# A change to a kernel

A Trainium2 kernel in Tile. Each change is traced through the code before it is run; then its result is given, and at the end why.

## The inputs

From the reference program:

~~~python
D_MODEL = 1024
BATCH = 1
SEQ = 512
DEPTH = 2
HEAD_DIM = 64
GROUP_HEADS = 4
GROUP_WIDTH = GROUP_HEADS * HEAD_DIM
N_GROUPS = 4
MIX_WIDTH = N_GROUPS * GROUP_WIDTH
BLOCK = 128
NEG_INF = -1e30
FOX_H = GROUP_HEADS
FOX_BIAS_INIT = 3.0
MLA_H = GROUP_HEADS
MLA_Q_RANK = D_MODEL // 4
MLA_KV_RANK = D_MODEL // 8
MLA_NOPE = HEAD_DIM
MLA_ROPE = HEAD_DIM // 2
MLA_V = HEAD_DIM
ROPE_THETA = 10000.0
SB_H = GROUP_HEADS
SWA_H = GROUP_HEADS
SWA_KV_H = 2
WINDOW = 128
D_FF = ((8 * D_MODEL + 767) // 768) * 256
ALPHA = (2.0 * DEPTH) ** 0.25
BETA = (8.0 * DEPTH) ** -0.25
SPLIT_SIZES = (
    FOX_H * HEAD_DIM, FOX_H * HEAD_DIM, FOX_H * HEAD_DIM, FOX_H,
    MLA_Q_RANK, MLA_KV_RANK, MLA_ROPE,
    SB_H * HEAD_DIM, SB_H * HEAD_DIM, SB_H * HEAD_DIM,
    SWA_H * HEAD_DIM, SWA_KV_H * HEAD_DIM, SWA_KV_H * HEAD_DIM,
)
IN_WIDTH = sum(SPLIT_SIZES)
MIX_WIDTH_2 = D_MODEL
DA_WIDTH = MIX_WIDTH_2 // 2
SC_WIDTH = MIX_WIDTH_2 // 4
DA_HEAD_DIM = 64
Q_BLOCK = 128
def setup_inputs(seed=0):
    out = dict(first_inputs(seed))
    for name, value in second_inputs(seed + 1).items():
        if name != "x":
            out[name + "_2"] = value
    return out
def setup_inputs(seed=0):
    import zlib
    import numpy as np
    out = dict(_drawn_inputs(seed))
    spreads = {}
    factors = {'fox_b_f': 26.392,
     'mla_g_q': 8.0,
     'mla_g_kv': 4.183,
     'swa_sinks': 3.68,
     'mix_g': 2.832,
     'ffn1_norm_2': 4.28,
     'lam_k1_2': 5.857,
     'lam_k2_2': 8.0,
     'subln_gain_2': 20.45,
     'lru_conv_b_2': 13.626,
     'lru_ba_2': 170.939,
     'lru_bx_2': 64.0,
     'ffn2_norm_2': 6.345,
     'final_norm_2': 21.102,
     'mix_norm_2': 3.077,
     'lru_wa_2': 3.109}
    for name, (base, spread) in spreads.items():
        noise = np.random.default_rng([zlib.crc32(name.encode()), seed]).standard_normal(out[name].shape)
        drawn = base * np.exp(spread * noise) if base else spread * noise
        out[name] = __import__('jax').numpy.asarray(drawn.astype(out[name].dtype))
    for name, factor in factors.items():
        out[name] = (out[name] * factor).astype(out[name].dtype)
    return out
~~~

## The kernel

This version passes the check below. Parts that the changes do not touch are left out, as marked.

~~~python
import math
from contextlib import ExitStack
import numpy as np
import concourse.bass as bass
import concourse.tile as tile
from concourse import mybir
from concourse._compat import with_exitstack
F32 = mybir.dt.float32
F32R = mybir.dt.float32r
BF16 = mybir.dt.bfloat16
I32 = mybir.dt.int32
AF = mybir.ActivationFunctionType
ALU = mybir.AluOpType
AX = mybir.AxisListType
P = 128
S = 512
D = 1024
ND = D // P
NB = S // P
# ... lines 20 to 24 left out
HALF = S // 2
# ... lines 26 to 30 left out
def _constants():
# ... lines 32 to 44 left out
    cos, sin = np.cos(ang).T, np.sin(ang).T
# ... lines 46 to 69 left out
def model_kernel(ctx: ExitStack, tc: tile.TileContext, A: dict, out: bass.AP, n1=DEPTH, n2=DEPTH):
    nc = tc.nc
    V, T, SC, G = nc.vector, nc.tensor, nc.scalar, nc.gpsimd
    gp = ctx.enter_context(tc.tile_pool(name="gp", bufs=1))
    wp = ctx.enter_context(tc.tile_pool(name="wp", bufs=1))
    tp = ctx.enter_context(tc.tile_pool(name="tp", bufs=1))
    sp = ctx.enter_context(tc.tile_pool(name="sp", bufs=3))
    pp = ctx.enter_context(tc.tile_pool(name="pp", bufs=1, space=bass.MemoryType.PSUM))
    dp = ctx.enter_context(tc.tile_pool(name="dp", bufs=1, space=bass.MemoryType.DRAM))
    ctx.enter_context(tc.manual_schedule(engines={mybir.EngineType.PE}))
    banks = {"mm": [0, 1, 2, 3], "sc": [4, 5]}
    held = {}
    def in_turn(kind, name):
        i = next(i for i in banks[kind] if i not in held.values())
        banks[kind].remove(i)
        banks[kind].append(i)
# ... lines 86 to 92 stand in the diff
        for key in keys:
            del held[key]
    def mmt(name="mm"):
        return in_turn("mm", name)
    def sct(name="sc"):
        return in_turn("sc", name)
    def more_scores():
        assert not held and len(banks["mm"]) == 4
        banks["sc"] += banks["mm"][2:]
        del banks["mm"][2:]
    def more_sums(first):
        n = slice(0, 2) if first else slice(2, 4)
        banks["mm"] = banks["sc"][n] + banks["mm"]
        del banks["sc"][n]
    def ptt():
        return pp.tile([P, 512], F32, tag="pt", bufs=1, name="pt")
    def pvt(name="pv"):
        return pp.tile([P, 512], F32, tag="pv", bufs=1, name=name)
    def tmp(name="tmp"):
        return tp.tile([P, 512], F32, tag="tmp", bufs=6, name=name)
    pend = []
    def tick(us, run=False):
        for p in pend:
            p[0] -= us
        while run and pend and pend[0][0] <= 0:
            pend.pop(0)[1]()
# ... lines 119 to 124 stand in the diff
    gp.tile([P, 96], F32, name="lead")
    sp.tile([P, 40], F32, name="foot", bufs=1)
    X = gp.tile([P, ND, S], F32, name="X")
    XH = gp.tile([P, ND, S], F32R, name="XH")
    XL = gp.tile([P, ND, S], F32R, name="XL")
    SA = gp.tile([P, S], F32, name="SA")
    SQ = gp.tile([P, S], F32, name="SQ")
    BC = SA
    ident = gp.tile([P, P], F32, name="ident")
    nc.sync.dma_start(ident, A["c_ident"])
    def wchunk(w, r0, nkt, c0, ncol, split=True, parts=1, place=None):
        raw = wp.tile([P, 1056], F32, tag="raw", bufs=3, name="raw")
        rv = raw[:, :nkt * ncol].rearrange("p (k c) -> p k c", k=nkt)
        nc.sync.dma_start(rv, w[r0:r0 + nkt * P, c0:c0 + ncol].rearrange("(k p) c -> p k c", p=P))
        if not split:
            return rv
        hv, lv = place if place is not None else wsplit(nkt, ncol)
        if place is None:
            SC.copy(hv, rv)
        for i in range(0, nkt, nkt // parts):
            ks = slice(i, i + nkt // parts)
            if place is not None:
                SC.copy(hv[:, ks], rv[:, ks])
            V.tensor_sub(lv[:, ks], rv[:, ks], hv[:, ks].bitcast(F32))
        return hv, lv
# ... lines 150 to 154 left out
    def mm3(ps, wh, wl, xh, xl, start, stop, us):
        T.matmul(ps, wh, xh, start=start, stop=False)
        T.matmul(ps, wh, xl, start=False, stop=False)
        T.matmul(ps, wl, xh, start=False, stop=stop)
# ... lines 159 to 164 left out
    def split(hi, lo, src):
        SC.copy(hi, src)
        V.tensor_sub(lo, src, hi.bitcast(F32))
    def split_scaled(hi, lo, src, g):
        SC.activation(hi, src, AF.Copy, scale=g)
        V.scalar_tensor_tensor(lo, src, g, hi.bitcast(F32), op0=ALU.mult, op1=ALU.subtract)
    def rsqrt(ve, n, out=None):
        y = sp.tile([P, 8], F32, tag="ry", name="ry")
        sh = sp.tile([P, 8], I32, tag="rsh", name="rsh")
        q = sp.tile([P, 8], F32, tag="rq", name="rq")
        hv = sp.tile([P, 8], F32, tag="rhv", name="rhv")
        y, sh, q, hv = y[:, :n], sh[:, :n], q[:, :n], hv[:, :n]
        V.tensor_single_scalar(sh, ve.bitcast(I32), 1, op=ALU.arith_shift_right)
        V.tensor_scalar(y.bitcast(I32), sh, -1, 0x5F3759DF, op0=ALU.mult, op1=ALU.add)
        V.tensor_scalar(hv, ve, -0.5, None, op0=ALU.mult)
        for i in range(3):
            V.tensor_mul(q, y, y)
# ... lines 182 to 187 stand in the diff
    def const_col(v, i):
        c = cst[:, 32 * i:32 * i + 1]
        V.memset(c, v)
        return c
# ... lines 192 to 199 stand in the diff
        ps = pvt("wake")
        for i in range(11):
            T.matmul(ps, z[:, :P], z, start=True, stop=True)
    def turn_x(xin, hh):
        hs = slice(hh * HALF, (hh + 1) * HALF)
        xps = []
        for t in range(0, ND, 2):
            ps = (mmt("xT") if t < 4 else sct("xT")).rearrange("p (m s) -> p m s", m=2)
            for m in range(2):
                for b in range(2):
                    T.transpose(ps[:, m, b * P:(b + 1) * P],
                                xin[2 * hh + b][:, (t + m) * P:(t + m + 1) * P], ident)
            xps.append((t, ps))
        def parts(n, keep=True):
            for t, ps in xps[parts.done:parts.done + n]:
                SC.copy(XH[:, t:t + 2, hs], ps)
                V.tensor_sub(XL[:, t:t + 2, hs], ps, XH[:, t:t + 2, hs].bitcast(F32))
# ... lines 217 to 219 left out
        def copies():
            for t, ps in xps:
                SC.copy(X[:, t:t + 2, hs], ps)
# ... lines 223 to 226 left out
    for vi, vec in enumerate((VEC_A, VEC_B)):
# ... lines 228 to 232 left out
    def load_columns():
        for vi, vec in enumerate((VEC_A, VEC_B)):
            rows = sum(n for _, n in vec)
            vr = tp.tile([P, P], F32, tag="vr", bufs=2, name="vr")
            for name, n in vec:
                a = A[name]
# ... lines 239 to 242 left out
            def fn(vi=vi, vr=vr, rows=rows):
# ... lines 244 to 263 left out
    def rms_later(box, wait=4.8):
        def stats():
            st = pvt("st")
            tok_sums(st, 0, SQ, range(NB), mcol)
            ve = sp.tile([P, NB], F32, tag="ve", name="ve")
# ... lines 269 to 273 left out
            def bc():
                bp = ptt()
                for j in range(NB):
                    bcast(bp[:, j * P:(j + 1) * P], rt[:, j:j + 1])
                    tick(0.11)
                SC.copy(BC, bp)
            later(4.6, bc)
        later(wait, stats)
# ... lines 282 to 288 left out
    class Norm1:
# ... lines 290 to 294 left out
        def pair(self, q, ps):
            if q == 0:
                with tc.high_priority(offset=PRIO):
                    for t in range(2):
                        V.scalar_tensor_tensor(X[:, t], X[:, t], ALPHA, ps[t], op0=ALU.mult, op1=ALU.add)
                    V.tensor_add(SA, X[:, 0], X[:, 1])
                def stats():
                    st = pvt("st")
                    tok_sums(st, 0, SA, range(NB), qcol)
                    m0 = sp.tile([P, NB], F32, tag="m0", name="m0")
                    self.m0 = m0
                    def bc():
                        bp = sct()
                        for j in range(NB):
                            bcast(bp[:, j * P:(j + 1) * P], m0[:, j:j + 1])
                            tick(0.11)
                        with tc.high_priority(offset=PRIO):
                            for t in (2, 3, 0, 1, 4, 5, 6, 7):
                                if t < 2:
                                    V.tensor_sub(X[:, t], X[:, t], bp)
                                    self.square(t)
                                else:
                                    V.scalar_tensor_tensor(X[:, t], X[:, t], ALPHA, bp,
                                                           op0=ALU.mult, op1=ALU.subtract)
                                if t == 3 and self.then is not None:
                                    self.then()
                    with tc.high_priority(offset=PRIO):
                        V.tensor_copy(m0, st[:, :NB])
                    later(1.0, bc)
                later(2.0, stats)
# ... lines 325 to 330 left out
        def bank(self, hh, t0, bank):
            hs = slice(hh * HALF, (hh + 1) * HALF)
            bk = bank.rearrange("p (m s) -> p m s", m=2)
            with tc.high_priority(offset=PRIO):
                V.tensor_add(X[:, t0:t0 + 2, hs], X[:, t0:t0 + 2, hs], bk)
                s = tmp("sq").rearrange("p (m s) -> p m s", m=2)
                SC.activation(s, X[:, t0:t0 + 2, hs], AF.Square)
# ... lines 338 to 350 stand in the diff
                tok_sums(st, 2, SQ, (2 * hh, 2 * hh + 1), mcol)
                with tc.high_priority(offset=PRIO):
                    nm = sp.tile([P, 2], F32, tag="nmean", name="nmean")
                    V.scalar_tensor_tensor(nm, self.m0[:, 2 * hh:2 * hh + 2], 0.25, st[:, 0:2],
                                           op0=ALU.mult, op1=ALU.subtract)
                    ve = sp.tile([P, NB], F32, tag="ve", name="ve")
                    V.scalar_tensor_tensor(ve[:, :2], nm, -1.0, nm, op0=ALU.mult, op1=ALU.mult)
                    V.scalar_tensor_tensor(ve[:, :2], ve[:, :2], 1e-5, st[:, 2:4], op0=ALU.add, op1=ALU.add)
                    rn = sp.tile([P, 4], F32, tag="rn", name="rn")
                    rsqrt(ve[:, :2], 2, rn[:, 0:2])
                    V.tensor_mul(rn[:, 2:4], nm, rn[:, 0:2])
                def bc():
                    bp = sct()
                    for j in range(4):
                        bcast(bp[:, j * P:(j + 1) * P], rn[:, j:j + 1])
                        tick(0.11)
                    def tile_(t):
                        w = tmp("nw")[:, :HALF]
                        V.tensor_mul(w, X[:, t, hs], bp[:, :HALF])
                        V.tensor_add(w, w, bp[:, HALF:])
                        SC.activation(X[:, t, hs], w, AF.Identity, scale=self.g(t), bias=self.b(t))
                        if self.nxt is None:
                            SC.copy(XH[:, t, hs], X[:, t, hs])
                            G.tensor_sub(XL[:, t, hs], X[:, t, hs], XH[:, t, hs].bitcast(F32))
                        else:
                            split_scaled(XH[:, t, hs], XL[:, t, hs], X[:, t, hs], self.nxt(t))
                    for t in range(ND):
                        if self.pace and hh == 0:
                            later(0.75, lambda t=t: tile_(t), after=True)
                        else:
                            tile_(t)
                    if self.nxt is not None:
                        if hh == 0:
                            self.rest = squares
                        else:
                            later(0.0, squares)
                def squares():
                    for t in range(ND):
                        if t == 0:
                            SC.activation(SQ[:, hs], X[:, t, hs], AF.Square)
                        else:
# ... lines 392 to 399 stand in the diff
        for q in qs:
            pq = [mmt("o"), mmt("o")]
            for k0 in range(0, nkt, 4):
                n = min(4, nkt - k0)
                wh, wl = wchunk(w, k0 * P, n, q * 256, 256)
                for m in range(2):
                    c = slice(m * P, (m + 1) * P)
                    for k in range(n):
                        hi, lo = hview(k0 + k)
                        mm3(pq[m], wh[:, k, c], wl[:, k, c], hi, lo, k0 + k == 0, k0 + k == nkt - 1, MF)
            consume(q, pq)
    def out_halves(w, nkt, hview, consume, qs, bank=None, ahead=False):
        want = [(q, k0) for q in qs for k0 in range(0, nkt, 4)]
        got = {}
        if ahead:
            got = {(q, k0): wchunk(w, k0 * P, 4, q * 256, 256) for q, k0 in want}
            return lambda: halves(nkt, hview, consume, qs, bank, w, want, got)
        halves(nkt, hview, consume, qs, bank, w, want, got)
    def halves(nkt, hview, consume, qs, bank, w, want, got):
        for hh in range(2):
            hs = slice(hh * HALF, (hh + 1) * HALF)
            banks = {q: mmt("oh") for q in qs}
            order = want if hh == 0 else want[-4:] + want[:-4]
            if hh:
                got = {c: got[c] for c in want[-4:]}
            seen = {q: 0 for q in qs}
            for q, k0 in order:
                n = min(4, nkt - k0)
                if (q, k0) not in got:
                    got[q, k0] = wchunk(w, k0 * P, n, q * 256, 256)
                wh, wl = got[q, k0]
                for m in range(2):
                    c = slice(m * P, (m + 1) * P)
                    for k in range(n):
                        hi, lo = hview(k0 + k)
                        first = seen[q] == 0
                        seen[q] += 1
                        mm3(banks[q][:, m * HALF:(m + 1) * HALF], wh[:, k, c], wl[:, k, c], hi[:, hs], lo[:, hs],
                            first, seen[q] == 2 * nkt, MH)
                if bank is not None and seen[q] == 2 * nkt:
                    bank(hh, 2 * q, banks[q])
            flush()
            consume(hh, [(2 * q, banks[q]) for q in qs])
    def half_units(units, between=None):
        res = []
        for hh in range(2):
            if hh:
                flush()
                if between is not None:
                    between()
            hs = slice(hh * HALF, (hh + 1) * HALF)
            banks = [mmt("hg"), mmt("hg")]
            for k in range(ND):
                for u in range(2):
                    wh, wl = units[u][k // 4]
                    for m in range(2):
                        c = slice(m * P, (m + 1) * P)
                        mm3(banks[u][:, m * HALF:(m + 1) * HALF], wh[:, k % 4, c], wl[:, k % 4, c],
                            XH[:, k, hs], XL[:, k, hs], k == 0 and m == 0, k == ND - 1 and m == 1, MH)
            res.append(banks)
        return res
    def half_group(w0, c0, w1, c1):
        ch = []
        for k0 in (0, 4):
            ch.append((wchunk(w0, k0 * P, 4, c0, 256, parts=PARTS), wchunk(w1, k0 * P, 4, c1, 256, parts=PARTS)))
        return half_units(list(zip(*ch)))
    def g_unit(w, c0, evac, ncol=256, bank=mmt, ch=None, parts=1):
        if ch is None:
            ch = [wchunk(w, k0 * P, 4, c0, ncol, parts=parts) for k0 in (0, 4)]
        yield from g_chunks(ch, evac, ncol, bank)
    def g_chunks(ch, evac, ncol=256, bank=mmt):
        for m in range(ncol // P):
            ps = bank("u")
            hold("unit")
            c = slice(m * P, (m + 1) * P)
            for k in range(ND):
# ... lines 476 to 481 stand in the diff
    def g_unit_tok(w, c0, evac):
        ch = [wchunk(w, k0 * P, 4, c0, 256) for k0 in (0, 4)]
        for j in range(NB):
            ps = mmt("ut")[:, :256]
            hold("unit")
            js = slice(j * P, (j + 1) * P)
            for k in range(ND):
                wh, wl = ch[k // 4]
                T.matmul(ps, XH[:, k, js], wh[:, k % 4], start=(k == 0), stop=False)
                T.matmul(ps, XH[:, k, js], wl[:, k % 4], start=False, stop=False)
                T.matmul(ps, XL[:, k, js], wh[:, k % 4], start=False, stop=(k == ND - 1))
                tick(MH, True)
                if k == ND - 1:
                    let_go("unit")
# ... lines 496 to 500 left out
    class Fill:
        def __init__(self, gens):
            self.gens, self.done, self.last, self.credit = list(gens), 0, 1000, 0.0
        def pull(self, last=1000):
            while self.gens and self.done < last:
# ... lines 506 to 511 left out
        def fill(self, us):
            self.credit += us
            while self.credit > 0:
                c = self.pull(self.last)
# ... lines 516 to 522 left out
        def settle(self):
            while held:
                self.credit -= self.pull()
    def ffn(gate, up, down, box, first_half, tail, mid=None, res=None, ch=(None, None)):
        with tc.tile_pool(name="ffn", bufs=1) as fp:
# ... lines 528 to 546 left out
            for p in range(NPAIR):
                if p == 4 and mid is not None:
                    mid()
                if p == 0 and first_half:
                    if res is None:
                        res = half_group(gate, 0, up, 0)
                    if box is not None:
                        rms_later(box, 1.0)
                        drain(g_unit(gate, 256, lambda m, ps: gnext.append(ps), bank=sct))
                        flush()
                    for hh in range(2):
                        hs = slice(hh * HALF, (hh + 1) * HALF)
# ... lines 559 to 610 left out
    def layer1(l):
        w_in = A["w_in"][l]
        with tc.tile_pool(name="at1", bufs=1) as ap_:
            O = [ap_.tile([P, NB, 256], F32, tag=f"O{g}", name=f"O{g}") for g in range(4)]
# ... lines 615 to 620 left out
            fb = sp.tile([P, 4], F32, tag="fb", bufs=1, name="fb")
            G.dma_start(fb, A["fox_b_f"][l].partition_broadcast(P))
            fe = sp.tile([P, 4], F32, tag="fe", bufs=1, name="fe")
            G.dma_start(fe, A["c_gate"])
            G.dma_start(sink, A["swa_sinks"][l].partition_broadcast(P))
            def tables():
                nc.sync.dma_start(rope, A["c_rope"])
# ... lines 628 to 631 left out
                nc.sync.dma_start(sr.rearrange("p (h k) -> p h k", h=4), A["c_sel"])
                ar = [tmp("ar"), tmp("ar")]
                for hh in range(2):
                    nc.sync.dma_start(ar[hh].rearrange("p (h k) -> p h k", h=2), A["c_alibi"][:, 2 * hh:2 * hh + 2])
                V.tensor_mul(fb, fb, fe)
                V.tensor_reduce(bf, fb, axis=AX.X, op=ALU.add)
                V.tensor_scalar(nsink, sink, -1.0, None, op0=ALU.mult)
                V.tensor_copy(sel, sr.rearrange("p (h k) -> p h k", h=4))
                for hh in range(2):
                    V.tensor_copy(alibi[:, 2 * hh:2 * hh + 2], ar[hh].rearrange("p (h k) -> p h k", h=2))
            xin = [O[j].rearrange("p i c -> p (i c)") for j in range(NB)]
# ... lines 643 to 666 stand in the diff
                ks = slice(k0 % 4, k0 % 4 + 2)
# ... lines 668 to 673 stand in the diff
                    SC.copy(hi[:, :, dst], rf[:, :, src])
                SC.copy(gate(hi), gsrc)
                for dst, src in cut:
                    V.tensor_sub(lo[:, :, dst], rf[:, :, src], hi[:, :, dst].bitcast(F32))
                V.tensor_sub(gate(lo), gsrc, gate(hi).bitcast(F32))
                if l == 0 and k0 == 4:
                    splits.copies()
            if l == 0:
                def second_half():
                    splits = turn_x(xin, 1)
                    splits(4, False)
                later(4.0, second_half)
# ... lines 686 to 688 left out
            for hh in range(2):
                hs = slice(hh * HALF, (hh + 1) * HALF)
                bm = res[hh][1]
                SC.copy(lat[2][:, hs], bm[:, :HALF])
                V.tensor_copy(mz[:, hs], bm[:, HALF:])
                for m in range(2):
                    SC.copy(lat[m][:, hs], res[hh][0][:, m * HALF:(m + 1) * HALF])
# ... lines 696 to 699 left out
            def lat_norm():
                s0, s1, s2 = tmp("s0"), tmp("s1"), tmp("s2")
                SC.activation(s2, lat[2], AF.Square)
                SC.activation(s0, lat[0], AF.Square)
                SC.activation(s1, lat[1], AF.Square)
                V.tensor_add(s0, s0, s1)
                def stats():
                    st = pvt("st")
                    tok_sums(st, 0, s2, range(NB), kcol)
                    tok_sums(st, NB, s0, range(NB), qcol)
# ... lines 710 to 716 stand in the diff
                            bcast(bp[:, j * P:(j + 1) * P], r[:, c0 + j:c0 + j + 1])
                            tick(0.11)
                        with tc.high_priority(offset=PRIO):
                            for i in tiles:
# ... lines 721 to 728 stand in the diff
            def forget():
                rt1 = tmp("rt1")
                V.tensor_mul(rope[0:32], mz[0:32], rope[0:32])
                V.tensor_mul(rt1[0:32], mz[32:64], rope[32:64])
                V.tensor_add(rope[0:32], rope[0:32], rt1[0:32])
                e, one = tmp("e"), tmp("one")
                hp = slice(64, 128)
# ... lines 736 to 741 left out
                V.tensor_tensor_scan(mz[hp], one[hp], e[hp], 0.0, ALU.mult, ALU.subtract)
# ... lines 743 to 770 left out
            def g_mla_w():
# ... lines 772 to 775 left out
                for dst, src in ((slice(0, 96), slice(0, 96)), (slice(96, 112), slice(80, 96)),
                                 (slice(112, 128), slice(64, 80))):
                    SC.copy(uh[:, :, dst], rv[:, :, src])
                    V.tensor_sub(ul[:, :, dst], rv[:, :, src], uh[:, :, dst].bitcast(F32))
                kvhl = ap_.tile([P, 2, 512], F32R, tag="m2", name="kvhl")
                kvr = wchunk(A["mla_w_ukv"][l], 0, 1, 0, 512, split=False)
                split(kvhl[:, 0], kvhl[:, 1], kvr[:, 0])
# ... lines 783 to 788 left out
                for j in range(NB):
                    js = slice(j * P, (j + 1) * P)
                    ps = mmt("mv")[:, :256].rearrange("p (h d) -> p h d", h=4)
                    T.matmul(ps, LH[:, 2, js], kvh[:, :, 64:128], start=True, stop=False)
                    T.matmul(ps, LH[:, 2, js], kvl[:, :, 64:128], start=False, stop=False)
                    T.matmul(ps, LL[:, 2, js], kvh[:, :, 64:128], start=False, stop=True)
# ... lines 795 to 797 left out
            def g_mla_qk(h):
# ... lines 799 to 801 left out
                ps = mmt("uq")
# ... lines 803 to 810 left out
                pk = mmt("uk")
                mm3(pk[0:64], kvh[:, h, 0:64], kvl[:, h, 0:64], LH[:, 2], LL[:, 2], True, True, MF)
                V.tensor_copy(KH[0:64], pk[0:64])
                SC.copy(KH[64:96], rope[0:32])
                mla[h] = (QH, KH)
                yield MF
            wd = {}
            def wq_evac(m, ps):
                if m == 0:
                    wd["qk"] = ap_.tile([P, 4, S], F32, tag="qk", name="wqk")
# ... lines 821 to 826 stand in the diff
                else:
                    vt = tmp("vt")
                    SC.copy(vt, ps)
                    def fn():
                        vp = ptt()
                        for j in range(NB):
                            T.transpose(vp[:, j * P:(j + 1) * P], vt[:, j * P:(j + 1) * P], ident)
# ... lines 834 to 836 left out
                    later(1.0, fn)
            def norm_group(g):
                ss = sp.tile([P, NB], F32, tag="ss", name="ss")
# ... lines 840 to 842 left out
                ve = sp.tile([P, NB], F32, tag="ve", name="ve")
                V.tensor_scalar(ve, ss, 1.0 / 256, 1e-6, op0=ALU.mult, op1=ALU.add)
                r = rsqrt(ve, NB)
                for i in range(NB):
                    V.tensor_scalar(O[g][:, i], O[g][:, i], r[:, i:i + 1], None, op0=ALU.mult)
            def turn_group(g, c):
                ps = (mmt if g else sct)("tg")
                for i in range(NB):
                    T.transpose(ps[:, i * P:(i + 1) * P], O[g][:, i, c * P:(c + 1) * P], ident)
# ... lines 852 to 854 left out
            w_o = A["w_o"][l]
            def xview(k):
                return XH[:, k], XL[:, k]
            def g_wo(q, ks, start, stop):
                for k in ks:
                    if (q, k // 4) not in wo:
                        wo[q, k // 4] = wchunk(w_o, (k // 4) * 512, 4, q * 256, 256)
                    wh, wl = wo[q, k // 4]
                    for m in range(2):
                        if start and k == ks[0]:
                            wo["ps", 2 * q + m] = mmt("o")
                            hold(2 * q + m)
                        c = slice(m * P, (m + 1) * P)
# ... lines 868 to 893 left out
            def soft_step(h, i, scores, kb, vfn, extra, hd, pr, b, Og, use_sink):
                def make():
# ... lines 896 to 911 left out
                    if i == NB - 1:
                        def fin():
# ... lines 914 to 969 left out
            for u in range(2):
                hds, pr = [{}, {}], {}
                for i in range(NB):
                    for b in range(2):
                        h = 2 * u + b
                        kb = [i] if i == 0 else [i - 1, i]
                        def extra(s, c, j, last, u=u):
                            T.matmul(s, identb, alibi[:, 2 * u + c, 256 - min(j + 1, 2) * P:], start=False, stop=last)
# ... lines 978 to 990 left out
            for u in range(2):
                hds, pr = [{}, {}], {}
                for i in range(NB):
                    for b in range(2):
                        h, nk = 2 * u + b, (i + 1) * P
                        def extra(s, c, j, last, u=u):
                            nk = (j + 1) * P
                            T.matmul(s, sel[:, 2 * u + c], CR[:, :nk], start=False, stop=False)
                            tick(max(0.11, nk / 2400))
                            cmask(s, j, "c_causal", last)
# ... lines 1001 to 1010 left out
                            None, hds[b], pr, b, O[0], False)))
            gw = g_mla_w()
            next(gw)
            drain(g_unit(w_in, 1956, wq_evac, parts=PARTS))
            wkv = g_unit(w_in, 2212, wkv_evac, parts=PARTS)
            for _ in range(8):
# ... lines 1017 to 1022 stand in the diff
            fill = Fill([g_mla_qk(1), wkv, g_mla_qk(2), g_mla_qk(3),
                         g_unit(w_in, 1188, sq_evac), g_unit(w_in, 1444, sk_evac), g_unit_tok(w_in, 1700, sv_evac),
                         g_unit(w_in, 0, fq_evac), g_unit(w_in, 256, fk_evac),
                         g_unit_tok(w_in, 512, fv_evac)])
            limits = {0: 2, 4: 3, 8: 4, 12: 7, 32: 10, 48: 1000}
            quotas = {0: 1.5, 32: 1.75, 48: 0.9, 52: 0.35, 57: 0.5}
# ... lines 1029 to 1045 left out
            def quota(s):
                fill.last = limits.get(s, fill.last)
                quo[0] = quotas.get(s, quo[0])
                for fn in at.get(s, ()):
                    fn()
                return quo[0]
            pre = [[], []]
            def ffn_chunk(i, u):
# ... lines 1054 to 1060 left out
                pre[u].append(wchunk((A["w_gate"], A["w_up"])[u][l], 512 * i, 4, 0, 256, parts=4,
                                     place=[x.rearrange("p (k c) -> p k c", c=256) for x in t]))
            for j, iu in enumerate(((0, 0), (0, 1), (1, 0), (1, 1))):
# ... lines 1064 to 1077 left out
            last = out_halves(w_o, ND, xview, ln.half, (2, 3), ln.bank, ahead=True)
# ... lines 1079 to 1097 left out
    def setup2():
# ... lines 1099 to 1118 left out
        SC.activation(e, e, AF.Exp, scale=-1.0)
        V.tensor_scalar(s, e, 2.0, None, op0=ALU.add)
# ... lines 1121 to 1124 left out
        for n in (13, 11, 9, 7, 5, 3, 1):
            V.tensor_mul(p, p, s2)
            V.tensor_scalar(p, p, 1.0 / n, None, op0=ALU.add)
        V.tensor_mul(p, p, s)
        V.tensor_scalar(e, lam, -1.0, 0.0, op0=ALU.mult, op1=ALU.max)
        V.scalar_tensor_tensor(p, p, 2.0, e, op0=ALU.mult, op1=ALU.add)
        V.tensor_scalar(nsp[:, :4], p, -8.0, None, op0=ALU.mult)
        rb = sp.tile([32, 8], F32, tag="rb", bufs=1, name="rb")
        G.dma_start(rb, A["rel_bias_2"])
        oh = tmp("oh")
        G.dma_start(oh[:32, :384], A["c_oh"])
        tm = tmp("tm")
        G.dma_start(tm[:8, :384], A["c_t5m"])
        def fn():
            ps = pvt()
            T.matmul(ps[:8, :384], rb, oh[:32, :384], start=True, stop=True)
            V.tensor_add(tm[:8, :384], tm[:8, :384], ps[:8, :384])
            G.dma_start(wt5, tm[:8, :384])
        later(30.0, fn)
    def layer2(l):
        w_in = A["w_in_2"][l]
        box = {}
        def res_pair(nxt, scale):
            def f(q, ps):
                for m in range(2):
                    t = 2 * q + m
                    V.scalar_tensor_tensor(X[:, t], ps[m], scale, X[:, t], op0=ALU.mult, op1=ALU.add)
# ... lines 1152 to 1159 left out
            return f
        def final_tail(down, nkt, hview):
            def gain(ts, hs):
                for t in ts:
                    SC.activation(X[:, t, hs], X[:, t, hs], AF.Copy, scale=col("final_norm_2", t))
            def turn(ps, j, t0):
                for t in range(4):
# ... lines 1167 to 1172 stand in the diff
                bank = banks[0][1].rearrange("p (m s) -> p m s", m=2)
                s = tmp("sq").rearrange("p (m s) -> p m s", m=2)
                for m in range(2):
                    V.scalar_tensor_tensor(X[:, 6 + m, hs], bank[:, m], 0.5, X[:, 6 + m, hs],
# ... lines 1177 to 1192 stand in the diff
                        o = [tmp("fo"), tmp("fo")]
                        V.tensor_scalar(o[0], got[j, 0], r[:, a:a + 1], None, op0=ALU.mult)
                        SC.activation(o[1], got[j, 1], AF.Copy, scale=r[:, a:a + 1])
# ... lines 1196 to 1204 stand in the diff
            ffn_tail(lambda t: col("mix_norm_2", 8 * l + t)))
        with tc.tile_pool(name="at2", bufs=1) as ap_:
            YH = ap_.tile([P, ND, S], F32R, name="YH")
            YL = ap_.tile([P, ND, S], F32R, name="YL")
            anti = ap_.tile([P, P], F32R, name="anti")
            ar = tmp("ar")
            G.dma_start(ar[:, :P], A["c_anti"])
# ... lines 1212 to 1216 left out
            drain(g_unit(w_in, 0, lambda m, ps: keep.append(ps)))
            flush()
            rt = box["rt"]
            def q_evac(u):
                def f(m, ps):
                    V.scalar_tensor_tensor(q[:, 2 * u + m], ps, 0.125, BC, op0=ALU.mult, op1=ALU.mult)
# ... lines 1223 to 1227 left out
            drain(g_unit(w_in, 256, q_evac(1)))
            xr, gel = {}, {}
            def lx_evac(m, ps):
# ... lines 1231 to 1237 left out
                for kk in range(3):
                    V.scalar_tensor_tensor(y, xp[:, kk:kk + S], cw(kk), y, op0=ALU.mult, op1=ALU.add)
# ... lines 1240 to 1253 left out
            drain(g_unit(w_in, 2304, lx_evac))
            drain(g_unit(w_in, 2560, lg_evac))
            drain(g_unit(w_in, 512, k_evac(0)))
# ... lines 1257 to 1292 left out
            drain(g_unit(w_in, 768, k_evac(1)))
            for u in range(2):
                drain(g_unit_tok(w_in, 1024 + 256 * u,
# ... lines 1296 to 1319 left out
            def bias(h):
                traw = tmp("traw").rearrange("p (a c) -> p a c", a=2)
                src = bass.AP(tensor=wt5.tensor, offset=wt5.offset + 2 * h * 384,
# ... lines 1323 to 1328 left out
            def da_step(h, i, a, hd):
                def make():
# ... lines 1331 to 1338 left out
                    if a == 0 and i in (0, 2):
# ... lines 1340 to 1351 left out
                        for g in groups:
                            for j in g:
                                w = (j + 1) * P
                                n = min(w, 256)
                                for b in range(2):
                                    for t in range(2):
                                        T.matmul(hd["s", j, b][:, w - n:], anti, T5[h][t][:, b, 256 - n:],
# ... lines 1359 to 1370 left out
                    c = sp.tile([P, 1], F32, tag="cc", name="cc")
                    with tc.high_priority(offset=AFTER):
                        V.reciprocal(c, rs[:, 1, i:i + 1])
                        V.scalar_tensor_tensor(c, c, lamc[:, l:l + 1], rs[:, 0, i:i + 1], op0=ALU.mult, op1=ALU.mult)
                        V.scalar_tensor_tensor(p0[:, :nk], pa[:, :nk], c, p0[:, :nk], op0=ALU.mult, op1=ALU.subtract)
                    st.pr, st.kb, st.fin = p0, list(range(i + 1)), None
                    st.vfn = lambda j: v[:, j, h * P:(h + 1) * P]
                    def pv_out():
                        if "pv" not in hd:
                            hd["pv"] = pvt()
                        return hd["pv"][:, i * P:(i + 1) * P]
                    st.pv_out = pv_out
                    if i == NB - 1:
                        def fin():
                            ri = sp.tile([P, NB], F32, tag="ri", name="ri")
                            V.reciprocal(ri, rs[:, 0])
                            o = tmp("o").rearrange("p (i d) -> p i d", i=NB)
                            V.scalar_tensor_tensor(o, hd["pv"].rearrange("p (i d) -> p i d", i=NB), -1.0,
                                                   ri.unsqueeze(2).to_broadcast([P, NB, P]),
                                                   op0=ALU.mult, op1=ALU.mult)
                            ss = sp.tile([P, NB], F32, tag="ss", name="ss")
                            for i_ in range(NB):
                                jk = tmp("jk")
                                SC.activation(jk[:, :P], o[:, i_], AF.Square, accum_out=ss[:, i_:i_ + 1])
                            ve = sp.tile([P, NB], F32, tag="ve", name="ve")
                            V.tensor_scalar(ve, ss, 1.0 / P, 1e-5, op0=ALU.mult, op1=ALU.add)
# ... lines 1397 to 1403 stand in the diff
                                split_scaled(YH[:, h], YL[:, h], ps, col("subln_gain_2", l))
                            later(10.0, fn)
                        st.fin = fin
                    return st
                return make
            fill = Fill([g_unit(w_in, 1792, sc_c_evac), g_unit(w_in, 2048, sc_x_evac),
                         g_unit(w_in, 1536, sc_b_evac)])
            wo = {}
            w_o = A["w_out_2"][l]
            def g_wo(ks, first, last, qs=(0, 1)):
                for kk in ks:
                    for q_ in qs:
                        if (q_, kk // 4) not in wo:
                            wo[q_, kk // 4] = wchunk(w_o, (kk // 4) * 512, 4, q_ * 256, 256)
                        wh, wl = wo[q_, kk // 4]
                        for m in range(2):
                            if first and kk == ks[0]:
                                wo["ps", 2 * q_ + m] = mmt("o")
                                hold(2 * q_ + m)
                            c = slice(m * P, (m + 1) * P)
                            mm3(wo["ps", 2 * q_ + m], wh[:, kk % 4, c], wl[:, kk % 4, c], YH[:, kk], YL[:, kk],
                                first and kk == ks[0], last and kk == ks[-1], MF)
# ... lines 1426 to 1475 left out
    if not n1:
        load_columns()
        with tc.tile_pool(name="xin", bufs=1) as xp_:
            xin = [xp_.tile([P, D], F32, name=f"xin{j}") for j in range(NB)]
# ... lines 1480 to 1527 left out
~~~

## The check

Each version is built for the chip and then run in the instruction-level simulator with its race detector on. The run must end, and the outputs must be finite and agree with the reference within bounds. A version can fail by a data race, a semaphore race, a deadlock, NaN or inf, wrong values, a read of memory that it has not written, or a refusal by the build. The simulator fills memory that was never written with NaN and refuses most reads of bytes that still belong to an earlier tile. Tile gives a tile its slot at its first write; tiles of one tag take their slots in the order in which the code first writes them, while other ready work may be reordered; a deadlock over slots is found when the kernel is built.

## Change 1, to the kernel above

~~~diff
--- before.py
+++ after.py
@@ -86,7 +86,7 @@
         t = pp.tile([P, 512], F32, tag=f"bank{i}", bufs=1, name=name)
         last[0] = i
         return t
-    last = [0]
+    last, unit = [0], [0]
     def hold(key):
         held[key] = last[0]
     def let_go(*keys):
@@ -119,6 +119,9 @@
     def later(us, fn, after=False):
         last = max([p[0] for p in pend], default=0.0)
         pend.append([last + us if after else max(us, last), fn])
+    def between(n, fn):
+        n = min(n, len(pend))
+        pend.insert(n, [pend[n - 1][0] if n else 0.0, fn])
     def flush():
         while pend:
             pend.pop(0)[1]()
@@ -182,6 +185,15 @@
             V.tensor_mul(q, q, hv)
             V.scalar_tensor_tensor(y if i < 2 or out is None else out, q, 1.5, y, op0=ALU.add, op1=ALU.mult)
         return y if out is None else out
+    def rsqrt_by_root(ve, n):
+        y = sp.tile([P, 8], F32, tag="ry", name="ry")[:, :n]
+        q = sp.tile([P, 8], F32, tag="rq", name="rq")[:, :n]
+        SC.activation(q, ve, AF.Sqrt)
+        V.reciprocal(y, q)
+        V.scalar_tensor_tensor(q, y, -0.5, ve, op0=ALU.mult, op1=ALU.mult)
+        V.tensor_mul(q, q, y)
+        V.scalar_tensor_tensor(y, q, 1.5, y, op0=ALU.add, op1=ALU.mult)
+        return y
     def bcast(dst, col):
         T.transpose(dst, col.to_broadcast([P, P]), ident)
     cst = gp.tile([P, 96], F32, name="cst")
@@ -192,8 +204,8 @@
     mcol = const_col(1.0 / D, 0)
     qcol = const_col(1.0 / 256, 1)
     kcol = const_col(1.0 / 128, 2)
-    def load_x(xin, j):
-        (nc.scalar if j in (0, 2) else nc.sync).dma_start(xin[j], A["x"][0, j * P:(j + 1) * P, :])
+    def load_x(xin, j, c0=0, n=D):
+        (nc.scalar if j in (0, 2) else nc.sync).dma_start(xin[j][:, c0:c0 + n], A["x"][0, j * P:(j + 1) * P, c0:c0 + n])
     def wake():
         z = tp.tile([P, 512], BF16, tag="tmp", bufs=6, name="zeros")
         V.memset(z, 0.0)
@@ -338,13 +350,18 @@
                 for m in range(2):
                     G.tensor_add(SA[:, hs], SA[:, hs], X[:, t0 + m, hs])
             self.sqs.append(s)
-        def half(self, hh, banks):
+            if self.pace and hh:
+                between(2 if len(self.sqs) == 2 else 1, lambda: self.add_squares(hh))
+        def add_squares(self, hh):
             hs = slice(hh * HALF, (hh + 1) * HALF)
             for s in self.sqs:
                 for m in range(2):
                     with tc.high_priority(offset=PRIO):
                         V.tensor_add(SQ[:, hs], SQ[:, hs], s[:, m])
             self.sqs = []
+        def half(self, hh, banks):
+            hs = slice(hh * HALF, (hh + 1) * HALF)
+            self.add_squares(hh)
             def stats():
                 st = pvt("st")
                 tok_sums(st, 0, SA, (2 * hh, 2 * hh + 1), mcol)
@@ -392,8 +409,8 @@
                             s = tmp("sq")[:, :HALF]
                             SC.activation(s, X[:, t, hs], AF.Square)
                             V.tensor_add(SQ[:, hs], SQ[:, hs], s)
-                later(3.8, bc)
-            later(5.6 if self.pace and hh else 3.6, stats)
+                later(4.0 if self.pace and hh else 3.8, bc)
+            later(4.2 if self.pace and hh else 3.6, stats)
             if hh and self.nxt is not None:
                 later(0.0, self.rest)
     def out_pairs(w, nkt, hview, consume, qs):
@@ -476,6 +493,7 @@
                 wh, wl = ch[k // 4]
                 mm3(ps, wh[:, k % 4, c], wl[:, k % 4, c], XH[:, k], XL[:, k], k == 0, k == ND - 1, MF)
                 if k == ND - 1:
+                    unit[0] = held["unit"]
                     let_go("unit")
                     evac(m, ps)
                 yield MF
@@ -643,24 +661,27 @@
             order = ExitStack()
             if l == 0:
                 order.enter_context(tc.manual_schedule(engines={mybir.EngineType.DVE, mybir.EngineType.Activation}))
-                load_x(xin, 0)
-                load_x(xin, 1)
+                for j in range(2):
+                    load_x(xin, j, 0, D // 2)
                 wake()
             chq, chm = [], []
+            rf0 = wchunk(w_in, 0, 2, 768, 420, split=False)
             if l == 0:
+                for j in range(2):
+                    load_x(xin, j, D // 2, D // 2)
                 splits = turn_x(xin, 0)
             def gate(ap):
                 return ap[:, :, 192:256].rearrange("p k (r h) -> p k r h", h=4)
             cut = ((slice(0, 160), slice(260, 420)), (slice(160, 176), slice(404, 420)),
                    (slice(176, 192), slice(388, 404)))
             for k0 in range(0, ND, 2):
-                rf = wchunk(w_in, k0 * P, 2, 768, 420, split=False)
+                rf = wchunk(w_in, k0 * P, 2, 768, 420, split=False) if k0 else rf0
                 if l == 0 and k0 == 2:
                     load_x(xin, 2)
                 if l == 0 and k0 == 4:
                     load_x(xin, 3)
                 if l == 0 and k0 < 4:
-                    splits(2)
+                    splits(1)
                 if k0 % 4 == 0:
                     chq.append(wsplit(4, 256))
                     chm.append(wsplit(4, 256))
@@ -668,6 +689,8 @@
                 hi, lo = [t[:, ks] for t in chq[-1]]
                 SC.copy(hi, rf[:, :, 4:260])
                 V.tensor_sub(lo, rf[:, :, 4:260], hi.bitcast(F32))
+                if l == 0 and k0 < 4:
+                    splits(1)
                 hi, lo = [t[:, ks] for t in chm[-1]]
                 gsrc = rf[:, :, 0:4].unsqueeze(2).to_broadcast([P, 2, 16, 4])
                 for dst, src in cut:
@@ -710,7 +733,7 @@
                     ve = sp.tile([P, 2 * NB], F32, tag="ve2", name="ve2")
                     with tc.high_priority(offset=PRIO):
                         V.tensor_scalar(ve, st[:, :2 * NB], 1e-6, None, op0=ALU.add)
-                        r = rsqrt(ve, 2 * NB)
+                        r = rsqrt_by_root(ve, 2 * NB)
                     def bc(tiles, c0):
                         bp = sct()
                         for j in range(NB):
@@ -721,8 +744,8 @@
                                 gcol = col("mla_g_q", 2 * l + i) if i < 2 else col("mla_g_kv", l)
                                 V.scalar_tensor_tensor(lat[i], lat[i], gcol, bp, op0=ALU.mult, op1=ALU.mult)
                                 split(LH[:, i], LL[:, i], lat[i])
-                    later(5.2, lambda: bc((2,), 0))
-                    later(5.9, lambda: bc((0, 1), NB))
+                    later(5.6, lambda: bc((2,), 0))
+                    later(6.3, lambda: bc((0, 1), NB))
                 later(5.5, stats)
             lat_norm()
             CR = ap_.tile([P, S], F32R, name="CR")
@@ -821,6 +844,7 @@
                 SC.activation(wd["qk"][:, m], ps, AF.Copy, scale=0.125)
             def wkv_evac(m, ps):
                 if m == 0:
+                    held["kv"] = unit[0]
                     for kv in range(2):
                         SC.copy(wd["qk"][0:64, 2 + kv], ps[64 * kv:64 * kv + 64])
                         V.tensor_copy(wd["qk"][64:128, 2 + kv], ps[64 * kv:64 * kv + 64])
@@ -1017,6 +1041,7 @@
                 next(wkv)
             flush()
             drain(gw)
+            let_go("kv")
             drain(g_mla_qk(0))
             for _ in range(4):
                 next(wkv)
@@ -1167,6 +1192,13 @@
                     T.transpose(ps[:, t * P:(t + 1) * P], X[:, t0 + t, j * P:(j + 1) * P], ident)
                     tick(0.215)
                 return ps
+            def ahead(hh):
+                js = (2 * hh, 2 * hh + 1)
+                got = {(j, 0): turn(sct("fin"), j, 0) for j in js}
+                st = pvt("st")
+                for a, j in enumerate(js):
+                    T.matmul(st[:, a:a + 1], SQ[:, j * P:(j + 1) * P], mcol, start=(a == 0), stop=False)
+                ahead.of = got, st
             def consume(hh, banks):
                 hs = slice(hh * HALF, (hh + 1) * HALF)
                 js = (2 * hh, 2 * hh + 1)
@@ -1177,16 +1209,16 @@
                                            op0=ALU.mult, op1=ALU.add)
                     SC.activation(s[:, m], X[:, 6 + m, hs], AF.Square)
                 gain((6, 7), hs)
-                got = {(j, 0): turn(sct("fin"), j, 0) for j in js}
+                if hh == 0:
+                    ahead(hh)
+                got, st = ahead.of
                 def stats():
-                    st = pvt("st")
-                    for a, j in enumerate(js):
-                        for i, src in enumerate((SQ[:, j * P:(j + 1) * P], s[:, 0, a * P:(a + 1) * P],
-                                                 s[:, 1, a * P:(a + 1) * P])):
-                            T.matmul(st[:, a:a + 1], src, mcol, start=(i == 0), stop=(i == 2))
+                    for m in range(2):
+                        for a in range(2):
+                            T.matmul(st[:, a:a + 1], s[:, m, a * P:(a + 1) * P], mcol, start=False, stop=(m + a == 2))
                     ve = sp.tile([P, NB], F32, tag="ve", name="ve")
                     V.tensor_scalar(ve[:, :2], st[:, :2], 1e-6, None, op0=ALU.add)
-                    r = rsqrt(ve[:, :2], 2)
+                    r = rsqrt_by_root(ve[:, :2], 2)
                     got[js[0], 1] = turn(ptt(), js[0], 4)
                     got[js[1], 1] = turn(mmt("fin"), js[1], 4)
                     for a, j in enumerate(js):
@@ -1196,9 +1228,13 @@
                         for h2 in range(2):
                             (nc.scalar if a and h2 else nc.sync).dma_start(
                                 out[0, j * P:(j + 1) * P, 512 * h2:512 * (h2 + 1)], o[h2])
+                    if hh == 0:
+                        later(6.0, lambda: ahead(1))
                 later(2.2, stats)
             out_pairs(down, nkt, hview, res_pair(None, 0.5), range(3))
             gain(range(6), slice(0, S))
+            root = sp.tile([P, 8], F32, tag="rhv", name="root")
+            SC.activation(root[:, :1], mcol, AF.Sqrt)
             out_halves(down, nkt, hview, consume, (3,))
             flush()
         ffn(A["ffn1_gate_2"][l], A["ffn1_up_2"][l], A["ffn1_down_2"][l], box, l == 0 and n1 > 0,
@@ -1397,7 +1433,7 @@
                             r = rsqrt(ve, NB)
                             V.tensor_tensor(o, o, r.unsqueeze(2).to_broadcast([P, NB, P]), ALU.mult)
                             def fn():
-                                ps = ptt()
+                                ps = ptt() if h else mmt()
                                 for i_ in range(NB):
                                     T.transpose(ps[:, i_ * P:(i_ + 1) * P], o[:, i_], ident)
                                     tick(0.11)
~~~

### Trace

1. The diff by hunk.
   - `unit` is a one-element list beside `last`.
   - `between(n, fn)` inserts into `pend`.
   - `rsqrt_by_root` uses tags `ry` and `rq`.
   - `load_x` takes a column range.
   - `Norm1.add_squares` is cut out of `half`, and `bank` queues it. Two delays in `half` change.
   - `g_chunks` records `held["unit"]`.
   - Layer 1's start splits the x loads, hoists the first weight chunk to `rf0`, and calls `splits(1)` four times.
   - `lat_norm` uses the new root and later delays.
   - `held["kv"]` is set in `wkv_evac` and dropped after `drain(gw)`.
   - The final tail gets `ahead`, which moves the transposes in banks `sc` and the first sums in `pv`. A `root` tile in tag `rhv` is added.
   - The head 0 turn takes `mmt()` instead of `ptt()`.

2. `between`. Can it break the order of `pend`? With `len(pend)=5, n=2`, the entry goes to index 2 with the time of index 1, so times stay non-decreasing. With an empty list, n=0 and the time is 0.0, which the next running tick or a `flush` pops. `half_units` has a parameter named `between`, but it shadows the name only inside that function, and `bank` in `Norm1` sees the outer one.

3. `rsqrt_by_root`. `q=sqrt(ve)` and `y=1/q`. Then `q=(y*-0.5)*ve`, `q=q*y=-0.5*ve*y²` and `y=(q+1.5)*y`, which is one Newton step for ve^-1/2. Every read is of a slice of width n that was written just before. For `lat_norm` n=8 fills the whole tile; in the tail n=2, and `r[:, a:a+1]` has a in 0..1. The input is a mean of squares plus 1e-6, so it is positive. The Trainium skill's ScalarE page gives measured sqrt error of at most 58 ULP on [1,2), and the Newton step shrinks that further. VectorE and ScalarE alternate, and each consumer follows its producer in code, so in-order engines form no cycle. The allocations of `ry` and `rq` per call are as before.

4. `load_x`. `xin[j]` is [P, 1024] in both callers. In layer 1, columns 0:512 and 512:1024 of j=0,1 are both issued before `turn_x(xin, 0)`. That call transposes t=0..7 for b=0,1, so every byte has a writer earlier in code. The default call still covers 0:1024 for j=2,3 and for the `n1=0` path. No gap.

5. `rf0`. Its call is `wchunk(w_in, 0, 2, 768, 420, split=False)`, the same as the loop's k0=0 call. For k0=2,4,6 the loop calls as before. Tag `raw` has three slots: k0=6 takes the slot of `rf0`, whose reads stand in trip k0=0, ahead on both ordered engines. `turn_x` allocates no `raw`, so the tag's order is unchanged. 2*420=840 fits 1056.

6. `splits(1)` is called twice in k0=0 and twice in k0=2, four entries of `xps` in all, as `splits(2)` twice gave. `splits.copies()` at k0=4 follows all four. The line that advances `parts.done` is left out; the slice `xps[parts.done:parts.done + n]` only makes sense with an advance by n. Could ACT and DVE, both in manual order here, wait on each other? ACT copies XH for t=0 after PE's transposes. DVE subtracts next. ACT then copies `hi` from `rf0`, which needs only the DMA. PE's transposes need only DMAs and `ident`. No cycle.

7. `bank` with `pace` and hh=1. The first call has `len(sqs)=1` and inserts at 1. The second has 2 if the first entry has not run, otherwise 1. Could squares be counted twice or lost? `add_squares` consumes all of `self.sqs` and then empties it. `halves` calls `flush()` before `consume`, and `half` calls `add_squares` once more on what remains. Each `s` is thus added once, into `SQ[:, 256:512]`. The queued hh=0 work reads `SQ` through tokens 0 and 1, which is the other half. The `tmp` tiles are released sooner than before, so six slots come under less pressure.

8. `g_chunks` sets `unit[0] = held["unit"]` before `let_go("unit")`, and `evac` runs after both, so `held["kv"]` names the bank just filled. `wkv` is stepped by `next` eight times; ND=8, so the k=7 evacuation with m=0 runs inside the eighth. Hence `let_go("kv")` finds its key. While it is held, `flush`, `drain(gw)` choose among three other `mm` banks. The one hidden part is what `g_mla_w` holds; its printed uses are one `mmt("mv")` per j. `mmt` needs only one unheld bank. The key is gone before the later `assert not held` in `more_scores`.

9. Final tail, first half. `consume(0)` runs `ahead(0)`: two `sct` banks with transposes of X tiles 0..3, gained beforehand by `gain(range(6), ...)`. Then come matmuls on `SQ` into `st` columns 0 and 1, with `start` true only for a=0. Does the a=0 start spoil anything? It clears the bits of the whole bank; column 1 is then overwritten because its bit is clear, and its own bit is set. The PSUM page describes exactly this idiom. Nothing sets `start` afterwards, so stats adds m=0 for a=0,1 and m=1 for a=0,1. Each column gets SQ+s0+s1, three terms as before. `stop` has no effect on data.

10. Final tail, second half. Does `ahead(1)` exist before `consume(1)` reads `ahead.of`? Stats 0 queues it with `later(6.0, ...)`; `halves` runs `flush()` before `consume`, and `flush` loops until `pend` is empty, even if stats 0 runs only there. Stats 0 holds `got, st` as locals of `consume(0)`, so the replacement of `ahead.of` does not touch them. `ahead(1)` takes the `sc` and `pv` banks after every stats 0 read of them in code (`ve` and the `o` outputs), so Tile's release waits order reuse. X tiles 0..3 and SQ are not written by `consume(1)`, which writes tiles 6 and 7 only.

11. `mmt("fin")` during hh=1: the accumulating `oh` bank was moved to the end of its list at its call. The next pick is another bank of the four printed, provided layer 2 has them back.

12. `root`: a [P,8] tile in `rhv`, column 0 written by ScalarE from `mcol`, never read. Its slot is released after that one write. The shape matches the tag.

13. Head 0 turn: `mmt()` in `fn`, read at once by `split_scaled`. Can no `mm` bank be free? A filling unit holds one. `g_wo` with qs (0,1) holds four, and it starts on lines left out. The turn is queued at most a small delay after head 0's last step, with three heads still to come and the fill units of two column blocks each ahead of the sums. Printed lines show no clash: `held` keeps the unit's bank from being chosen, and Tile orders the rest.

14. Weighing. No printed line gives a fault. The riskiest new access is the `st` accumulation left open from `ahead(1)` to stats 1; it is closed by `flush()` before `consume(hh, ...)` and by the single `start=(a == 0)`. The residual risk is the head 0 bank choice against unseen holds. The version is expected to pass.

Verdict before the run: it passes the check (chance of passing: 87 in 100).

### Result

The version passed the check.

## Why change 1 passed

A near version produced NaN or inf:

~~~text
NonfiniteError: xT_141 has 65536 nan elements, 100%
~~~

From that version to this one:

~~~diff
--- before.py
+++ after.py
@@ -666,5 +666,8 @@
                 wake()
             chq, chm = [], []
+            rf0 = wchunk(w_in, 0, 2, 768, 420, split=False)
             if l == 0:
+                for j in range(2):
+                    load_x(xin, j, D // 2, D // 2)
                 splits = turn_x(xin, 0)
             def gate(ap):
@@ -673,8 +676,5 @@
                    (slice(176, 192), slice(388, 404)))
             for k0 in range(0, ND, 2):
-                rf = wchunk(w_in, k0 * P, 2, 768, 420, split=False)
-                if l == 0 and k0 == 0:
-                    for j in range(2):
-                        load_x(xin, j, D // 2, D // 2)
+                rf = wchunk(w_in, k0 * P, 2, 768, 420, split=False) if k0 else rf0
                 if l == 0 and k0 == 2:
                     load_x(xin, 2)
~~~

The easiest place to break was the split load of `x`. `load_x(xin, j, 0, D // 2)` writes only columns 0 to 511 of `xin[0]` and `xin[1]`, while `turn_x(xin, 0)` transposes `(t + m) * P` for all eight column blocks. The t=4 and t=6 banks need columns 512 to 1023. In this version `load_x(xin, j, D // 2, D // 2)` stands just before `splits = turn_x(xin, 0)`, so Tile has a write on which each transpose depends.

The near version had that same load inside the `for k0` loop at `k0 == 0`, after `turn_x`. Tile derives dependencies from the order in which accesses are traced, so those transposes had no earlier writer and the later DMAs became writes after their reads. The simulator fills unwritten memory with NaN. The message, `xT_141 has 65536 nan elements, 100%`, fits: 128 × 512 = 65536, one whole `xT` bank, and a bank with t=4 or t=6 reads only the second half of the columns. The message does not say which of the two it is, so that part is likely only.

Hoisting `rf0` keeps the first weight chunk ahead of the second-half loads in code; the loop reuses it at k0=0, so the values are the same. The rule comes from the code and the check's description. A chip run was not run; there the transposes would take stale SBUF bytes.

The trace in hindsight. The forecast was right. Step 4 decided it: it placed both halves of `xin[0]` and `xin[1]` before `turn_x(xin, 0)` and counted t=0..7, the very order that the near version lacks. Step 5 closed the companion move of `rf0`, and its three-slot count holds. Step 14 misplaces the close of the `st` accumulation: the `flush()` before `consume(1)` only makes sure that `ahead(1)` has opened it, and the matmuls of stats 1 close it, at the latest in the `flush()` after `out_halves`. The slip does not touch the verdict. Step 8 rested on left-out lines for what `g_mla_w` holds and for where `more_scores` is called; step 13 guessed at when `g_wo` starts; step 6 inferred how `parts.done` advances. The pass settles for this build that no bank choice found every `mm` bank held and that no assertion fired. It says nothing about PSUM timing on a chip.

To carry over. When one load is split into partial loads, check that every part is issued in code before the first read that covers its bytes, because Tile orders a read only after writes already traced.
